# A change to a kernel

A Trainium2 kernel in Tile. Each change is traced through the code before it is run; then its result is given, and at the end why.

## The inputs

From the reference program:

~~~python
D_MODEL = 1024
BATCH = 1
SEQ = 256
DEPTH = 1
HEAD_DIM = 64
SB_HEADS = 8
DIL_GROUPS = ((128, 1), (512, 4), (2048, 16))
DIL_HEADS_PER_GROUP = 4
N_DIL_GROUPS = len(DIL_GROUPS)
DIL_HEADS = DIL_HEADS_PER_GROUP * N_DIL_GROUPS
SB_WIDTH = SB_HEADS * HEAD_DIM
DIL_WIDTH = DIL_HEADS * HEAD_DIM
DIL_OUT_WIDTH = DIL_HEADS_PER_GROUP * HEAD_DIM
IN_COLS = 3 * SB_WIDTH + 3 * DIL_WIDTH + 2 * D_MODEL
Q_BLOCK = 128
ROPE_THETA = 10000.0
PEER_HEADS = 8
PEER_NKEYS = 128
PEER_EXPERTS = PEER_NKEYS * PEER_NKEYS
PEER_QDIM = 256
PEER_HALF = PEER_QDIM // 2
PEER_TOPK = 16
PEER_TOKEN_CHUNK = 128
N_MOD = 6
EPS = 1e-6
PLE_DIM = 256
SGU_CHUNK = 128
SGU_GROUPS = 8
SGU_WIDTH = D_MODEL
SGU_GROUP_DIM = SGU_WIDTH // SGU_GROUPS
ATT_HEADS = 16
ATT_WIDTH = ATT_HEADS * HEAD_DIM
MOBA_BLOCK = 256
MOBA_TOPK = 3
Q_CHUNK = 64
REL_BUCKETS = 32
REL_MAX_DIST = 1024
D_FF = 4 * D_MODEL
SPLITS = (SGU_WIDTH, SGU_WIDTH, ATT_WIDTH, ATT_WIDTH, ATT_WIDTH, D_MODEL, D_MODEL)
def setup_inputs(seed=0):
    out = dict(first_inputs(seed))
    for name, value in second_inputs(seed + 1).items():
        if name != "x":
            out[name + "_2"] = value
    return out
def setup_inputs(seed=0):
    import zlib
    import numpy as np
    out = dict(_drawn_inputs(seed))
    spreads = {}
    factors = {'b_ada': 5.446,
     'g_mix': 8.0,
     'g_ffn': 6.124,
     'ln_v_g_2': 4.943,
     'ln_v_b_2': 8.0,
     'norm_ple_g_2': 26.278}
    for name, (base, spread) in spreads.items():
        noise = np.random.default_rng([zlib.crc32(name.encode()), seed]).standard_normal(out[name].shape)
        drawn = base * np.exp(spread * noise) if base else spread * noise
        out[name] = __import__('jax').numpy.asarray(drawn.astype(out[name].dtype))
    for name, factor in factors.items():
        out[name] = (out[name] * factor).astype(out[name].dtype)
    return out
~~~

## The kernel

This version passes the check below. Parts that the changes do not touch are left out, as marked.

~~~python
import math
from contextlib import ExitStack
import numpy as np
import concourse.bass as bass
import concourse.tile as tile
from concourse import mybir
from concourse._compat import with_exitstack
F32 = mybir.dt.float32
F32R = mybir.dt.float32r
F16 = mybir.dt.float16
U32 = mybir.dt.uint32
AF = mybir.ActivationFunctionType
OP = mybir.AluOpType
AX = mybir.AxisListType
PSUM = bass.MemoryType.PSUM
DRAM = bass.MemoryType.DRAM
P = 128
T = 256
D = 1024
KD = D // P
# ... lines 21 to 35 left out
TB = 16
WSCALE = 2.0 ** 14
class Stream:
    def __init__(self, nc, raw, hl, items):
        self.nc, self.raw, self.hl, self.items = nc, raw, hl, items
        self.tiles = {}
# ... lines 42 to 44 left out
        self.lo_pool = 0.0
# ... lines 46 to 50 left out
            t = self.raw.tile([P, 2048], F32, name="wraw")
# ... lines 52 to 59 left out
            hi = self.hl.tile([P, 2048], F32R, name="whi")
# ... lines 61 to 80 left out
    def ahead(self, n):
        while len(self.ready) < self.taken + n and self.nproc < len(self.items):
            self.process()
    def until(self, pred):
        while not pred():
            self.process()
@with_exitstack
def block_kernel(ctx: ExitStack, tc: tile.TileContext, A, out, tap=lambda *a: None):
    nc = tc.nc
    ctx.enter_context(tc.manual_schedule())
    const = ctx.enter_context(tc.tile_pool(name="const", bufs=1))
    raw = ctx.enter_context(tc.tile_pool(name="raw", bufs=RAW_BUFS))
    hlp = ctx.enter_context(tc.tile_pool(name="hl", bufs=HL_BUFS))
    psA = ctx.enter_context(tc.tile_pool(name="psA", bufs=2, space=PSUM))
    dram = ctx.enter_context(tc.tile_pool(name="dram", bufs=1, space=DRAM))
# ... lines 96 to 102 left out
    nc.sync.dma_start(vec, A["vec"])
    xT = const.tile([P, KD, T], F32, name="xT")
    nc.scalar.dma_start(xT, A["x"])
    cst = const.tile([P, NCONST], F32, name="cst")
    ones = const.tile([P, P], F32, name="ones")
    nc.vector.memset(ones, 1.0)
    ident = cst[:, C_ID:C_ID + P]
    def col(name, k=0, n=1):
        i = VEC[name] * KD + k
        return vec[:, i:i + n]
    modc = const.tile([P, 6 * KD], F32, name="modc")
    gfm = const.tile([P, KD], F32, name="gfm")
    nc.vector.tensor_mul(gfm, col("g_final", 0, KD), col("norm_mix", 0, KD))
    gsc = const.tile([P, 2 * KD], F32, name="gsc")
    scol = const.tile([P, KD], F32, name="scol")
    act_set(SET_EXP)
    nc.scalar.activation(scol, col("c", 0, KD), AF.Tanh, scale=0.5)
# ... lines 120 to 155 stand in the diff
            mains.append(("w", A[name][i], name))
    def add_at(name, i):
        mains.append(("w", A[name][i], name))
    add("w_in", 19)
    add("sbo", 2)
    for i in range(19, 23):
        add_at("w_in", i)
    add("dilo", 1)
    add("w_out", 4)
    add("pq", 8)
# ... lines 166 to 172 left out
    add("w_in2", 28)
    add("w_out2", 4)
    add_at("ff1", 0)
    for i in range(16):
        if i + 1 < 16:
            add_at("ff1", i + 1)
        add_at("ff2", i)
    add("ple", 1)
    add("gate", 4)
    items = ada[:8]
# ... lines 183 to 189 stand in the diff
    def rel_table(rp):
        if True:
            rb = rp.tile([32, 16], F32, name="rb")
            nc.gpsimd.dma_start(rb, A["rel"])
            oh = rp.tile([32, 2, 384], F32, name="ohr")
            nc.gpsimd.dma_start(oh, A["ohrel"])
            ps = psA.tile([P, 2, T], F32, name="mm")
            pv = ps.rearrange("p a b -> p (a b)")
            nc.tensor.matmul(pv[:16, 0:384], rb, oh[:, 0, :], start=True, stop=True)
            v = rp.tile([16, 384], F32, name="relv")
            nc.vector.tensor_add(v, pv[:16, 0:384], oh[:16, 1, :])
            relrow = dram.tile([16, 384], F32, name="relrow")
            nc.gpsimd.dma_start(relrow, v)
            nc.gpsimd.dma_start(spread, bass.AP(tensor=relrow.tensor, offset=relrow.offset,
                                                ap=[[384, 16], [0, P], [1, 384]]))
    def mm3(ps, pairs):
        n = len(pairs)
        for i, (lh, ll, rh, rl) in enumerate(pairs):
# ... lines 208 to 231 stand in the diff
        return ps
    def accumulate(acc, hi, lo, ah, al, first, last):
        hv, lv = (x.rearrange("p (i d) -> p i d", i=2) for x in (hi, lo))
        for d, i in ([(d, i) for d in range(8) for i in range(2)] if last else
                     [(d, i) for i in range(2) for d in range(8)]):
            ps = acc[d // 2][:, d % 2, :]
            c = slice(d * P, (d + 1) * P)
            nc.tensor.matmul(ps, hv[:, i, c], ah[:, i, :], start=first and i == 0 and d % 2 == 0, stop=False,
                             skip_group_check=True)
            nc.tensor.matmul(ps, hv[:, i, c], al[:, i, :], start=False, stop=False, skip_group_check=True)
            nc.tensor.matmul(ps, lv[:, i, c], ah[:, i, :], start=False, stop=last and i == 1, skip_group_check=True)
    def split(pool, src, shape, tag, bufs=None):
        kw = {} if bufs is None else {"bufs": bufs}
        hi = pool.tile(shape, F32R, name=tag + "h", **kw)
        lo = pool.tile(shape, F32R, name=tag + "l", **kw)
        nc.scalar.copy(hi, src)
        nc.vector.tensor_sub(lo, src, hi)
# ... lines 249 to 261 stand in the diff
    rA, rB = rv[:, 0, :], rv[:, 1, :]
    def rsqrt(pool, v, r):
        act_set(SET_LN)
        y = pool.tile([P, T], F32, name="ny")
        nc.scalar.activation(y, v, AF.Ln)
        nc.scalar.activation(y, y, AF.Exp, scale=-0.5)
        t = pool.tile([P, T], F32, name="nt")
        nc.vector.tensor_mul(t, y, y)
        nc.vector.tensor_mul(t, t, v)
        nc.vector.tensor_scalar(t, t, -0.5, 1.5, op0=OP.mult, op1=OP.add)
        nc.vector.tensor_mul(r, y, t)
    def rstd(pool, ps, r):
        v = pool.tile([P, T], F32, name="nv")
        nc.vector.tensor_scalar(v, ps, 1.0 / D, EPS, op0=OP.mult, op1=OP.add)
        rsqrt(pool, v, r)
    def new_h():
        return hpool.tile([P, KD, T], F32R, name="hh"), hpool.tile([P, KD, T], F32R, name="hlo")
    def scaled(h, k, src, g):
        nc.scalar.activation(h[0][:, k, :], src[:, k, :], AF.Identity, scale=g[:, k:k + 1])
        nc.vector.scalar_tensor_tensor(h[1][:, k, :], src[:, k, :], g[:, k:k + 1], h[0][:, k, :],
# ... lines 282 to 296 stand in the diff
                nc.vector.tensor_scalar(xn[:, k, :], xn[:, k, :], gsc[:, k:k + 1], modc[:, SH1 + k:SH1 + k + 1],
                                        op0=OP.mult, op1=OP.add)
                nc.scalar.copy(h[0][:, k, :], xn[:, k, :])
                nc.vector.tensor_sub(h[1][:, k, :], xn[:, k, :], h[0][:, k, :])
        b1 = es.enter_context(open_pool("b1", 1))
        ac = es.enter_context(open_pool("b1c", 2))
        nc.scalar.dma_start(cst, A["cst"])
        c1 = b1.tile([P, NCONST1], F32, name="c1")
        nc.scalar.dma_start(c1, A["cst1"])
        cos, sin = c1[:, K_COS:K_COS + T], c1[:, K_SIN:K_SIN + T]
        dmask = c1[:, K_DIL:].rearrange("p (t g k) -> p t g k", t=2, g=3)
        qs = b1.tile([P, 4, T], F32, name="qs")
        ks = b1.tile([P, 4, T], F32, name="ks")
        vs = b1.tile([P, 2, 512], F32, name="vs")
        vd = b1.tile([P, 2, 768], F32, name="vd")
        qd = b1.tile([P, 3, 2, T], F32, name="qd")
        kd = b1.tile([P, 3, 2, T], F32, name="kd")
        sgs = b1.tile([P, KD, T], F32, name="sgs")
        sgd = b1.tile([P, KD, T], F32, name="sgd")
        osb = [b1.tile([P, 4, T], F32R, name=n) for n in ("osh", "osl")]
        odl = [b1.tile([P, 2, T], F32R, name=n) for n in ("odh", "odl")]
        def rope(dst, ps):
            t = ac.tile([P, 4, T], F32, name="dsT")
# ... lines 320 to 325 left out
        pes = ExitStack()
        pz = pes.enter_context(tc.tile_pool(name="pz", bufs=2, space=PSUM))
        pf = pes.enter_context(tc.tile_pool(name="pf", bufs=1, space=PSUM))
# ... lines 329 to 333 left out
        def sb_z(i):
            r = slice(64 * (i % 2), 64 * (i % 2) + 64)
# ... lines 336 to 338 left out
            lL = ac.tile([P, 2, 384], F32, name="ds")
# ... lines 340 to 396 left out
        def dl_t(i, pd):
# ... lines 398 to 401 left out
            for g in range(3):
                for kt in range(t + 1):
                    nc.tensor.transpose(pt[:, j, :], s[:, g, kt * P:(kt + 1) * P], ident)
                    j += 1
            sT = ac.tile([P, 6, P], F32, name="dsT")
            nc.scalar.copy(sT[:, 0:j, :], pt[:, 0:j, :])
            dst[i] = sT
        def dl_o(i, pd):
            hh, t = divmod(i, 2)
            sT = dst.pop(i)
# ... lines 412 to 414 left out
            r = slice(64 * (hh % 2), 64 * (hh % 2) + 64)
            j, n = 0, 3 * (t + 1)
            for g in range(3):
                for kt in range(t + 1):
                    c = (4 * g + hh) * 64
                    nc.tensor.matmul(o[r, t * P:(t + 1) * P], vd[:, kt, c:c + 64], sT[:, j, :],
# ... lines 421 to 432 left out
        for u in range(2):
            ps = unit_T("w_in", h)
            nc.scalar.activation(qs[:, 2 * u:2 * u + 2, :], ps, AF.Copy, scale=0.125)
        for u in range(2):
            ps = unit_T("w_in", h)
            nc.scalar.copy(ks[:, 2 * u:2 * u + 2, :], ps)
        s = 0
        for u in range(2):
            ps = unit_tok("w_in", h)
            nc.scalar.copy(vs[:, :, u * T:(u + 1) * T], ps)
            sb_step(s)
            s += 1
        for dst_t in (qd, kd):
            for g in range(3):
                ps = unit_T("w_in", h)
# ... lines 448 to 461 stand in the diff
            def gates(dst_t):
                nonlocal s
                for u in range(4):
                    ps = unit_T("w_in", h)
                    nc.scalar.activation(dst_t[:, 2 * u:2 * u + 2, :], ps, AF.Tanh, scale=0.5)
                    dl_step(s, pd)
                    s += 1
            def gated(ps, j, gt, dst_t):
                nc.vector.scalar_tensor_tensor(dst_t[:, j:j + 2, :], gt[:, j:j + 2, :], 1.0, ps, op0=OP.add, op1=OP.mult)
            gates(sgs)
            for u in range(2):
                for x, ps in enumerate(unit_T("sbo", osb, kt=4, nt=4)):
# ... lines 474 to 479 stand in the diff
                s += 1
        mg = [hpool.tile([P, KD, T], F32R, name=n) for n in ("hh", "hlo")]
        hi, lo = ws.next("dilo")
        hv, lv = (x.rearrange("p (k n) -> p k n", k=2) for x in (hi, lo))
        for j in range(0, KD, 2):
            ps = psA.tile([P, 2, T], F32, name="mm")
            for jj in range(2):
                c = slice((j + jj) * P, (j + jj + 1) * P)
                mm3(ps[:, jj, :], [(hv[:, k, c], lv[:, k, c], odl[0][:, k, :], odl[1][:, k, :]) for k in range(2)])
            gated(ps, j, sgd, sgd)
            nc.vector.tensor_add(sgs[:, j:j + 2, :], sgs[:, j:j + 2, :], sgd[:, j:j + 2, :])
            nc.scalar.copy(mg[0][:, j:j + 2, :], sgs[:, j:j + 2, :])
            nc.vector.tensor_sub(mg[1][:, j:j + 2, :], sgs[:, j:j + 2, :], mg[0][:, j:j + 2, :])
        tap("merged", sgs)
        ws.until(adone)
        es.close()
        es = ExitStack()
# ... lines 497 to 502 stand in the diff
            for jj in range(2):
# ... lines 504 to 510 stand in the diff
    def peer():
        es = ExitStack()
        pp = es.enter_context(open_pool("pp", 1))
        p2 = es.enter_context(open_pool("p2", 2))
        rts = ExitStack()
        rt = rts.enter_context(open_pool("rt", 1, side="right"))
        sub = [rt.tile([P, 16, P], F32, name=f"sub{tt}") for tt in range(2)]
        with open_pool("s1", 1) as s1:
            keys = s1.tile([P, 16, P], F32, name="keys")
            nc.gpsimd.dma_start(keys.rearrange("p a b -> p (a b)"), A["keys"])
            qT = s1.tile([P, 16, T], F32, name="qT")
            h = new_h()
            for k in range(KD):
                y = s1.tile([P, T], F32, name="nyk", bufs=3)
                nc.vector.scalar_tensor_tensor(y, xT[:, k, :], gsc[:, KD + k:KD + k + 1], rA, op0=OP.mult, op1=OP.mult)
                sh = modc[:, SH2 + k:SH2 + k + 1]
                nc.scalar.activation(h[0][:, k, :], y, AF.Identity, bias=sh)
                nc.vector.scalar_tensor_tensor(h[1][:, k, :], y, sh, h[0][:, k, :], op0=OP.add, op1=OP.subtract)
            for u in range(8):
                ps = unit_T("pq", h)
                nc.scalar.copy(qT[:, 2 * u:2 * u + 2, :], ps)
            for tt in range(2):
                for b in range(4):
                    ps = psA.tile([P, 2, T], F32, name="mm")
                    pv = ps.rearrange("p a b -> p (a b)")
                    for j in range(4):
                        i = 4 * b + j
                        nc.tensor.matmul(pv[:, j * P:(j + 1) * P], qT[:, i, tt * P:(tt + 1) * P], keys[:, i, :],
                                         start=True, stop=True)
                    nc.scalar.copy(sub[tt][:, 4 * b:4 * b + 4, :], pv.rearrange("p (a b) -> p a b", b=P))
# ... lines 541 to 550 left out
        def top16(vals, idx, src, tmp):
            nc.vector.max(vals[:, 0:8], src)
            nc.vector.max_index(idx[:, 0:8], vals[:, 0:8], src)
# ... lines 554 to 567 left out
        def decode(tt):
            ab = rt.tile([P, 2, 128], U32, name="ab")
            pv = pos.rearrange("p a b -> p (a b)")
# ... lines 571 to 604 left out
        ras = ExitStack()
# ... lines 606 to 617 left out
        def do_u(n):
            ps = unit_T("u", h)
            (dst, _, _), = ring(2 * n, 2)
            nc.scalar.activation(dst, ps, AF.Gelu_apprx_tanh)
        def hots(g, b):
            oj = p2.tile([P, P, TB], F16, name="oj")
            c = slice(b * TB, (b + 1) * TB)
            nc.vector.tensor_tensor(oj, iota, jT[:, None, c].to_broadcast([P, P, TB]), op=OP.is_equal)
            gs = [P, GROUP, TB]
            oi = p2.tile(gs, F16, name="oi")
            nc.vector.tensor_tensor(oi, iota[:, g * GROUP:(g + 1) * GROUP, :], iT[:, None, c].to_broadcast(gs),
                                    op=OP.is_equal)
            o1 = p2.tile(gs, F16, name="o1")
# ... lines 631 to 633 left out
        gates = [(g, b) for g in range(4) for b in range(T // TB)]
        hot = {}
        def gate_step():
            g, b = gates.pop(0)
            oj, o1, oi = hot.pop((g, b)) if (g, b) in hot else hots(g, b)
            gp = pg.tile([P, 512], F32, name="g")
            for t in range(TB):
                gv = gp[:, t * GROUP:(t + 1) * GROUP]
                nc.tensor.matmul(gv, oj[:, :, t], o1[:, :, t], start=True, stop=False)
                nc.tensor.matmul(gv, oj[:, :, t], oi[:, :, t], start=False, stop=True)
            gi = gp.rearrange("p (t i) -> p i t", t=TB)
            for a, o, m in ring(g * GROUP, GROUP):
                a = a[:, :, b * TB:(b + 1) * TB]
                nc.vector.scalar_tensor_tensor(a, gi[:, o:o + m, :], 1.0 / WSCALE, a, op0=OP.mult, op1=OP.mult)
        def gate_ahead():
            if gates:
                hot[gates[0]] = hots(*gates[0])
        acc2 = [pv_.tile([P, 2, T], F32, name=f"va{j}") for j in range(4)]
        av = {}
        def v_ahead(n):
            (src, _, _), = ring(2 * n, 2)
            av[n] = split(p2, src, [P, 2, T], "av")
        def do_v(n):
            hi, lo = ws.next("v")
            ah, al = av.pop(n)
# ... lines 659 to 672 stand in the diff
                    decode(n // 8)
            if n in (10, 18):
# ... lines 675 to 681 stand in the diff
        assert len(gates) == 3 * nb
        v_ahead(0)
# ... lines 684 to 724 stand in the diff
        rows = bm.tile([P, 2 * D], F32, name="rows")
        nc.gpsimd.dma_start(rows, bass.AP(tensor=A["rows"].tensor, offset=A["rows"].offset, ap=[[0, P], [1, 2 * D]]))
        bsp = b2.tile([P, 8, P], F32, name="bsp")
        nc.gpsimd.dma_start(bsp.rearrange("p a b -> p (a b)"),
                            bass.AP(tensor=A["bsp"].tensor, offset=A["bsp"].offset, ap=[[0, P], [1, D]]))
        wsp = b2.tile([P, 8, P], F32, name="wsp")
        nc.gpsimd.dma_start(wsp, A["wsp"])
        bias = b2.tile([P, 16, T], F32, name="bias")
        nc.gpsimd.dma_start(bias, bass.AP(tensor=spread.tensor, offset=spread.offset + 127,
# ... lines 734 to 740 stand in the diff
        yb = b2.tile([P, KD, T], F32, name="yb")
# ... lines 742 to 748 stand in the diff
                    dg = ac.tile([P, P], F32, name="dg")
                    nc.vector.scalar_tensor_tensor(dg, rB[:, tt * P:(tt + 1) * P], 1.0, ident, op0=OP.mult,
                                                   op1=OP.mult, accum_out=scl[:, tt:tt + 1])
            for tt in range(2):
                nc.scalar.activation(vv[:, tt, u * T:(u + 1) * T], ps[:, tt, :], AF.Gelu_apprx_tanh,
                                     scale=scl[:, tt:tt + 1])
        for u in range(4):
            ps = unit_T("w_in2", h)
            v = slice(2 * u, 2 * u + 2)
            nc.vector.tensor_mul(ya[:, v, :], ps, rB2)
            nc.scalar.activation(ya[:, v, :], ya[:, v, :], AF.Gelu_apprx_tanh)
            for k in (2 * u, 2 * u + 1):
                nc.vector.scalar_tensor_tensor(xT[:, k, :], xT[:, k, :], col("g_final", k), rA, op0=OP.mult, op1=OP.mult)
        tap("xb", xT)
        def layer_norm(tt):
            x = vv[:, tt, :]
            stt = ac.tile([P, 2, 6], F32, name="bst")
            for i in range(2):
                nc.vector.bn_stats(stt[:, i, :], x[:, i * 512:(i + 1) * 512])
            mv = ac.tile([P, 8], F32, name="bmv")
            nc.vector.bn_aggr(mv[:, 0:2], stt)
            nc.vector.tensor_scalar(mv[:, 2:3], mv[:, 1:2], EPS, None, op0=OP.add)
            nc.scalar.activation(mv[:, 3:4], mv[:, 2:3], AF.Ln)
            nc.scalar.activation(mv[:, 3:4], mv[:, 3:4], AF.Exp, scale=-0.5)
            nc.vector.tensor_mul(mv[:, 4:5], mv[:, 3:4], mv[:, 3:4])
            nc.vector.tensor_mul(mv[:, 4:5], mv[:, 4:5], mv[:, 2:3])
            nc.vector.tensor_scalar(mv[:, 4:5], mv[:, 4:5], -0.5, 1.5, op0=OP.mult, op1=OP.add)
            nc.vector.tensor_mul(mv[:, 3:4], mv[:, 3:4], mv[:, 4:5])
            nc.vector.tensor_scalar(x, x, mv[:, 0:1], mv[:, 3:4], op0=OP.subtract, op1=OP.mult)
            nc.vector.tensor_mul(x, x, rows[:, 0:D])
            nc.vector.tensor_add(x, x, rows[:, D:2 * D])
        pes = ExitStack()
        pz = pes.enter_context(tc.tile_pool(name="pz2", bufs=2, space=PSUM))
        pf = pes.enter_context(tc.tile_pool(name="pf2", bufs=1, space=PSUM))
        def mix(g):
            ps = pf.tile([P, 2, P], F32, name="mx")
            for n in range(2):
                nc.tensor.matmul(ps[:, n, :], vv[:, n, g * P:(g + 1) * P], wsp[:, g, :], start=True, stop=True)
            t = ac.tile([P, 2, P], F32, name="mxs")
            nc.vector.tensor_add(t, ps, bsp[:, g, None, :].to_broadcast([P, 2, P]))
            yv = ya[:, g, :].rearrange("p (n t) -> p n t", n=2)
            nc.vector.tensor_mul(yv, yv, t)
        st = {}
        def at_z(i):
# ... lines 793 to 802 left out
            nc.vector.tensor_scalar(m[:, 2:4], m[:, 0:2], -1.0, None, op0=OP.mult)
# ... lines 804 to 806 left out
            nc.vector.tensor_scalar(s[:, 0:P], s[:, 0:P], m[:, 6:7], None, op0=OP.mult)
            nc.vector.tensor_scalar(s[:, P:384], s[:, P:384], m[:, 7:8], None, op0=OP.mult)
            st[i] = s
        def at_t(i):
# ... lines 811 to 814 left out
            sT = ac.tile([P, 384], F32, name="asT")
            nc.scalar.copy(sT, pt)
            st[i] = sT
        def at_o(i):
            sT = st.pop(i)
            r = slice(64 * (i % 2), 64 * (i % 2) + 64)
# ... lines 821 to 823 left out
            c = slice(64 * i, 64 * i + 64)
# ... lines 825 to 837 left out
        def fill():
            at_step(step[0])
            step[0] += 1
        for b in range(4):
            ps = unit_T("w_in2", h)
            nc.vector.scalar_tensor_tensor(qT[:, 2 * b:2 * b + 2, :], ps, 0.125, rB2, op0=OP.mult, op1=OP.mult)
# ... lines 844 to 865 stand in the diff
            nc.scalar.activation(t, t, AF.Tanh, scale=0.5)
            return t
        for u in range(4):
            t = gate(unit_T("w_in2", h), "gt")
            yv = ya[:, 2 * u:2 * u + 2, :]
            nc.vector.scalar_tensor_tensor(yv, t, 1.0, yv, op0=OP.add, op1=OP.mult)
            fill()
        tap("ya", ya)
        mg = [bm.tile([P, KD, T], F32R, name=n) for n in ("vv", "rows")]
# ... lines 875 to 882 stand in the diff
            nc.scalar.copy(mg[0][:, v, :], t)
            nc.vector.tensor_sub(mg[1][:, v, :], t, mg[0][:, v, :])
# ... lines 885 to 921 stand in the diff
                fl = ac.tile([P, 2, T], F32R, name="fl")
                nc.vector.tensor_mul(r, r, r)
                nc.scalar.copy(fh, r)
                nc.vector.tensor_sub(fl, r, fh)
                hid[n] = (fh, fl)
            def ff2(n):
                fh, fl = hid.pop(n)
# ... lines 929 to 940 stand in the diff
                nc.vector.tensor_mul(t, acc2[j // 2], rA2)
# ... lines 942 to 948 stand in the diff
        hv, lv = (x.rearrange("p (k n) -> p k n", k=2) for x in (hi, lo))
        for j in range(0, KD, 2):
            ps = psA.tile([P, 2, T], F32, name="mm")
            for jj in range(2):
# ... lines 953 to 958 stand in the diff
        pn2 = psN.tile([P, T], F32, name="ssq2")
        for u in range(4):
            ps = unit_T("gate", h)
            v = slice(2 * u, 2 * u + 2)
            t = ac.tile([P, 2, T], F32, name="gt3")
            nc.vector.tensor_mul(t, ps, rB2)
# ... lines 965 to 971 stand in the diff
        o = b3.tile([P, KD, T], F32, name="o")
        for k in range(KD):
            nc.vector.scalar_tensor_tensor(o[:, k, :], xT[:, k, :], g[:, k:k + 1], rA, op0=OP.mult, op1=OP.mult)
            if k % 2:
                nc.sync.dma_start(ov[:, k - 1:k + 1, :], o[:, k - 1:k + 1, :])
# ... lines 977 to 985 stand in the diff
def _wide(w, kt, n):
    r, c = w.shape
    a = w.reshape(r // (kt * P), kt, P, c // n, n).transpose(0, 3, 2, 1, 4)
    return np.ascontiguousarray(a).reshape(-1, P, kt * n)
def _vec8(v):
    return np.ascontiguousarray(np.asarray(v).reshape(-1, P).T)
def _consts():
    i = np.arange(P)
    c = np.zeros((P, NCONST), np.float32)
    c[:, C_ID:C_ID + P] = np.eye(P)
    c[:, C_NTRI:C_NTRI + P] = np.where(i[:, None] > i[None, :], -1.0, 0.0)
# ... lines 997 to 1000 left out
    c1 = np.zeros((P, NCONST1), np.float32)
    half = 32
    inv = np.float32(10000.0) ** (-np.arange(half, dtype=np.float32) / np.float32(half))
    ang = np.arange(T, dtype=np.float32)[:, None] * inv[None, :]
    c1[:, K_COS:K_COS + T] = np.tile(np.cos(ang).T, (4, 1))
    c1[:, K_SIN:K_SIN + T] = np.tile(np.sin(ang).T, (4, 1))
    m = np.full((P, 2, 3, T), NEG, np.float32)
    s = np.arange(T)
    for tt in range(2):
        t = tt * P + i
        for g, (w, r) in enumerate(((128, 1), (512, 4), (2048, 16))):
            d = t[:, None] - s[None, :]
            m[:, tt, g][(d >= 0) & (d <= w) & (d % r == 0)] = 0.0
    c1[:, K_DIL:] = m.reshape(P, -1)
    dist = 255 - np.arange(384)
    n = np.maximum(dist, 0)
    nf = np.maximum(n, 16).astype(np.float32)
    large = 16 + (np.log(nf / np.float32(16)) / np.float32(math.log(1024 / 16)) * np.float32(16)).astype(np.int32)
    b = np.where(n < 16, n, np.minimum(large, 31))
    oh = np.zeros((32, 2, 384), np.float32)
    oh[b, 0, np.arange(384)] = 1.0
    oh[:, 0, dist < 0] = 0.0
    oh[:, 1, dist < 0] = NEG
    return c, c1, oh
def _pack(i):
    f = {k: np.asarray(v) for k, v in i.items()}
    a = {}
    a["x"] = np.ascontiguousarray(f["x"][0].T.reshape(KD, P, T).transpose(1, 0, 2))
    a["p"] = np.ascontiguousarray(f["p_2"][0, 0].T.reshape(2, P, T).transpose(1, 0, 2))
# ... lines 1030 to 1036 stand in the diff
        return x.transpose(0, 1, 3, 2, 4).reshape(D, 768)
    a["w_in"] = _cols(np.concatenate([w[:, :1536], halves(1536), halves(2304), w[:, 3072:]], axis=1))
    a["sbo"] = _wide(f["w_sb_o"][0], 4, 512)
    a["dilo"] = _wide(f["w_dil_o"][0], 2, 1024)
    a["w_out"] = _cols(f["w_out"][0])
    a["pq"] = _cols(f["w_pq"][0])
    a["keys"] = np.ascontiguousarray(f["peer_keys"][0].reshape(16, P, P).transpose(2, 0, 1)).reshape(P, -1)
# ... lines 1044 to 1050 left out
    parts.append(w[:, 5120:])
    a["w_in2"] = _cols(np.concatenate(parts, axis=1))
    a["w_out2"] = _cols(f["w_out_2"][0])
    a["ff1"] = _cols(f["w_ff1_2"][0])
# ... lines 1055 to 1057 left out
    a["rel"] = np.ascontiguousarray(f["rel_bias_2"])
    a["rows"] = np.concatenate([f["ln_v_g_2"][0], f["ln_v_b_2"][0]])
    a["bsp"] = np.ascontiguousarray(f["b_sgu_spatial_2"][0].reshape(-1))
    a["wsp"] = np.ascontiguousarray(f["w_sgu_spatial_2"][0].transpose(2, 0, 1))
    a["cst"], a["cst1"], a["ohrel"] = _consts()
    return a
def kernel(**inputs):
# ... lines 1065 to 1075 left out
    return np.ascontiguousarray(y.transpose(1, 0, 2).reshape(D, T).T).reshape(1, T, D)
~~~

## The check

Each version is built for the chip and then run in the instruction-level simulator with its race detector on. The run must end, and the outputs must be finite and agree with the reference within bounds. A version can fail by a data race, a semaphore race, a deadlock, NaN or inf, wrong values, a read of memory that it has not written, or a refusal by the build. The simulator fills memory that was never written with NaN and refuses most reads of bytes that still belong to an earlier tile. Tile gives a tile its slot at its first write; tiles of one tag take their slots in the order in which the code first writes them, while other ready work may be reordered; a deadlock over slots is found when the kernel is built.

## Change 1, to the kernel above

~~~diff
--- before.py
+++ after.py
@@ -120,36 +120,38 @@
     nc.vector.scalar_tensor_tensor(scol, scol, 1.0, col("c", 0, KD), op0=OP.add, op1=OP.mult)
     nc.vector.tensor_scalar(scol, scol, 0.5, None, op0=OP.mult)
     SH1, SC1, GT1, SH2, SC2, GT2 = (i * KD for i in range(6))
-    ada_done = [0, 0, 0]
+    ada_done = [0] * 6
     hpool = ctx.enter_context(tc.tile_pool(name="hpool", bufs=1))
     adap = ExitStack()
     ap_pool = adap.enter_context(tc.tile_pool(name="adap", bufs=1))
-    acc = ap_pool.tile([P, 2048], F32, name="adacc")
-    def ada_step(part, k):
+    acc = ap_pool.tile([P, D], F32, name="adacc")
+    acc0 = [acc, ap_pool.tile([P, D], F32, name="adacc2")]
+    def ada_step(part, kk):
         def fn(t):
-            if k == 0:
-                nc.vector.tensor_scalar(acc, t, scol[:, 0:1], None, op0=OP.mult)
-            else:
-                nc.vector.scalar_tensor_tensor(acc, t, scol[:, k:k + 1], acc, op0=OP.mult, op1=OP.add)
+            acc = acc0[part % 2]
+            for k in (2 * kk, 2 * kk + 1):
+                w = t[:, (k % 2) * D:(k % 2 + 1) * D]
+                if k == 0:
+                    nc.vector.tensor_scalar(acc, w, scol[:, 0:1], None, op0=OP.mult)
+                else:
+                    nc.vector.scalar_tensor_tensor(acc, w, scol[:, k:k + 1], acc, op0=OP.mult, op1=OP.add)
             ada_done[part] += 1
-            if k == KD - 1:
+            if kk == 3:
                 ps = psA.tile([P, 2, T], F32, name="mm")
                 pv = ps.rearrange("p a b -> p (a b)")
-                for j in range(16):
+                for j in range(KD):
                     nc.tensor.matmul(pv[:, j:j + 1], acc[:, j * P:(j + 1) * P], ones[:, 0:1],
                                      start=True, stop=True)
-                c0 = part * 16
-                nc.vector.tensor_add(modc[:, c0:c0 + 16], pv[:, 0:16], col("b_ada", c0, 16))
-                if part == 0:
-                    nc.vector.tensor_scalar(gsc[:, 0:KD], modc[:, SC1:SC1 + KD], 1.0, None, op0=OP.add)
+                m = modc[:, part * KD:(part + 1) * KD]
+                nc.vector.tensor_add(m, pv[:, 0:KD], col("b_ada", part * KD, KD))
                 if part == 1:
-                    nc.vector.tensor_scalar(modc[:, GT1:GT1 + KD], modc[:, GT1:GT1 + KD], 0.5, None, op0=OP.mult)
+                    nc.vector.tensor_scalar(gsc[:, 0:KD], m, 1.0, None, op0=OP.add)
                 if part == 2:
-                    nc.vector.scalar_tensor_tensor(gsc[:, KD:], modc[:, SC2:SC2 + KD], 1.0, col("g_ffn", 0, KD),
-                                                   op0=OP.add, op1=OP.mult)
+                    nc.vector.tensor_scalar(m, m, 0.5, None, op0=OP.mult)
+                if part == 4:
+                    nc.vector.scalar_tensor_tensor(gsc[:, KD:], m, 1.0, col("g_ffn", 0, KD), op0=OP.add, op1=OP.mult)
         return fn
-    ada = [("ada", A["w_ada"][k * P:(k + 1) * P, p * 2048:(p + 1) * 2048], ada_step(p, k))
-           for p in range(3) for k in range(KD)]
+    ada = [("ada", A["w_ada"][4 * p + kk], ada_step(p, kk)) for p in range(6) for kk in range(4)]
     mains = []
     def add(name, n):
         for i in range(n):
@@ -183,7 +185,7 @@
     rest = ada[8:]
     for i, m in enumerate(mains):
         items.append(m)
-        if rest and i >= 1:
+        if rest and i % 3 != 2:
             items.append(rest.pop(0))
     ws = Stream(nc, raw, hlp, items)
     spread = dram.tile([16, P, 384], F32, name="spread")
@@ -208,24 +210,39 @@
             nc.tensor.matmul(ps, lh, rh, start=i == 0, stop=False)
             nc.tensor.matmul(ps, lh, rl, start=False, stop=False)
             nc.tensor.matmul(ps, ll, rh, start=False, stop=i == n - 1)
-    def unit_T(name, h, kt=KD, nt=2):
+    def mm3k(ps, pairs_of):
+        for k in range(KD):
+            for j in range(2):
+                (lh, ll, rh, rl) = pairs_of(j, k)
+                nc.tensor.matmul(ps[:, j, :], lh, rh, start=k == 0 and j == 0, stop=False, skip_group_check=True)
+                nc.tensor.matmul(ps[:, j, :], lh, rl, start=False, stop=False, skip_group_check=True)
+                nc.tensor.matmul(ps[:, j, :], ll, rh, start=False, stop=k == KD - 1, skip_group_check=True)
+    def unit_T(name, h, kt=KD, nt=2, by_k=False):
         hi, lo = ws.next(name)
         hv = hi.rearrange("p (k n) -> p k n", k=kt)
         lv = lo.rearrange("p (k n) -> p k n", k=kt)
         res = []
         for j in range(0, nt, 2):
             ps = psA.tile([P, 2, T], F32, name="mm")
+            if by_k:
+                mm3k(ps, lambda jj, k: (hv[:, k, jj * P:(jj + 1) * P], lv[:, k, jj * P:(jj + 1) * P],
+                                        h[0][:, k, :], h[1][:, k, :]))
+                return ps
             for jj in range(2):
                 c = (j + jj) * P
                 mm3(ps[:, jj, :], [(hv[:, k, c:c + P], lv[:, k, c:c + P], h[0][:, k, :], h[1][:, k, :])
                                    for k in range(kt)])
             res.append(ps)
         return res if len(res) > 1 else res[0]
-    def unit_tok(name, h):
+    def unit_tok(name, h, by_k=False):
         hi, lo = ws.next(name)
         hv = hi.rearrange("p (k n) -> p k n", k=KD)
         lv = lo.rearrange("p (k n) -> p k n", k=KD)
         ps = psA.tile([P, 2, T], F32, name="mm")
+        if by_k:
+            mm3k(ps, lambda tt, k: (h[0][:, k, tt * P:(tt + 1) * P], h[1][:, k, tt * P:(tt + 1) * P],
+                                    hv[:, k, :], lv[:, k, :]))
+            return ps
         for tt in range(2):
             s = slice(tt * P, (tt + 1) * P)
             mm3(ps[:, tt, :], [(h[0][:, k, s], h[1][:, k, s], hv[:, k, :], lv[:, k, :]) for k in range(KD)])
@@ -249,13 +266,20 @@
         return hi, lo
     def open_pool(name, bufs, **kw):
         return tc.tile_pool(name=name, bufs=bufs, reuse_waits="tile", **kw)
-    def ssq(pool, ps, src, first, last, scale=None):
-        sq = pool.tile([P, 2, T], F32, name="sq", bufs=2)
+    def squares(pool, src, scale=None):
+        sq = pool.tile([P, 2, T], F32, name="sq")
         if scale is None:
             nc.scalar.activation(sq, src, AF.Square)
         else:
             for j in range(2):
                 nc.scalar.activation(sq[:, j, :], src[:, j, :], AF.Square, scale=scale[:, j:j + 1])
+        return sq
+    def ssum2(ps, a, b, first, last):
+        for j in range(2):
+            nc.tensor.matmul(ps[:, 0, :], ones, a[:, j, :], start=first and j == 0, stop=last and j == 1,
+                             skip_group_check=True)
+            nc.tensor.matmul(ps[:, 1, :], ones, b[:, j, :], start=False, stop=last and j == 1, skip_group_check=True)
+    def ssum(ps, sq, first, last):
         for j in range(2):
             nc.tensor.matmul(ps, ones, sq[:, j, :], start=first and j == 0, stop=last and j == 1)
     rv = const.tile([P, 2, T], F32, name="rv")
@@ -282,15 +306,16 @@
                                        op0=OP.mult, op1=OP.subtract)
     def block1():
         es = ExitStack()
-        with open_pool("np", 1) as np_, open_pool("psN", 1, space=PSUM) as psN:
+        with open_pool("np", 1) as np_, open_pool("psN", 1, space=PSUM) as psN, \
+                open_pool("npq", 2) as nq:
             ps = psN.tile([P, T], F32, name="ssq")
             for j in range(0, KD, 2):
-                ssq(np_, ps, xT[:, j:j + 2, :], j == 0, j == KD - 2)
+                ssum(ps, squares(nq, xT[:, j:j + 2, :]), j == 0, j == KD - 2)
             rstd(np_, ps, rA)
             xn = np_.tile([P, KD, T], F32, name="xn")
             for k in range(KD):
                 nc.vector.scalar_tensor_tensor(xn[:, k, :], xT[:, k, :], col("g_mix", k), rA, op0=OP.mult, op1=OP.mult)
-            ws.until(lambda: ada_done[0] == KD)
+            ws.until(lambda: ada_done[1] == 4)
             ws.ahead(1)
             h = new_h()
             for k in range(KD):
@@ -448,14 +473,13 @@
                 rope(dst_t[:, g], ps)
                 sb_step(s)
                 s += 1
-        rel_table(b1)
         for u in range(3):
             ps = unit_tok("w_in", h)
             nc.scalar.copy(vd[:, :, u * T:(u + 1) * T], ps)
             sb_step(s)
             s += 1
         pes.close()
-        adone = lambda: all(n == KD for n in ada_done)
+        adone = lambda: all(n == 4 for n in ada_done)
         act_set(SET_EXP)
         with tc.tile_pool(name="pd", bufs=1, space=PSUM) as pd:
             s = 0
@@ -474,6 +498,7 @@
                     gated(ps, 4 * u + 2 * x, sgs, sgs)
                 dl_step(s, pd)
                 s += 1
+            rel_table(b1)
             gates(sgd)
             while s < 10:
                 dl_step(s, pd)
@@ -497,6 +522,7 @@
         ac = es.enter_context(open_pool("np", 2))
         psN = es.enter_context(open_pool("psN", 1, space=PSUM))
         pn = psN.tile([P, T], F32, name="ssq")
+        sqs = []
         for u in range(4):
             ps = unit_T("w_out", mg)
             v = slice(2 * u, 2 * u + 2)
@@ -504,7 +530,10 @@
                 j = 2 * u + jj
                 nc.vector.scalar_tensor_tensor(xT[:, j, :], ps[:, jj, :], modc[:, GT1 + j:GT1 + j + 1], xT[:, j, :],
                                                op0=OP.mult, op1=OP.add)
-            ssq(ac, pn, xT[:, v, :], u == 0, u == 3)
+            sqs.append(squares(ac, xT[:, v, :]))
+            if u:
+                ssum(pn, sqs.pop(0), u == 1, False)
+        ssum(pn, sqs.pop(0), False, True)
         rstd(ac, pn, rA)
         tap("x1", xT)
         es.close()
@@ -659,14 +688,16 @@
             accumulate(acc2, hi, lo, ah, al, n == 0, n == nu - 1)
         nb = T // TB
         gu = GROUP // 2
-        ws.lo_pool = 0.75
+        ws.lo_pool = 1.0
         for n in range(2 * gu):
-            if n >= 19:
-                while len(gates) > 4 * nb - min(nb, -(-(n - 18) * nb // (2 * gu - 20))):
-                    gate_step()
-                    if n < 2 * gu - 1:
-                        gate_ahead()
+            due = 4 * nb - min(nb, -(-(n - 18) * nb // (2 * gu - 20))) if n >= 19 else 4 * nb
+            if len(gates) > due:
+                gate_step()
+                gate_ahead()
             do_u(n)
+            if len(gates) > due:
+                gate_step()
+                gate_ahead()
             if n < 16:
                 topk(n // 8, n % 8)
                 if n % 8 == 7:
@@ -675,7 +706,7 @@
                 turn(n // 16)
             if n == 18:
                 rts.close()
-                rb = es.enter_context(open_pool("rb", 1, side="right"))
+                rb = ras.enter_context(open_pool("rb", 1, side="right"))
                 rings.append(rb.tile([P, RING_B, T], F32, name="ringB"))
                 ws.lo_pool = 0.2
                 gate_ahead()
@@ -684,41 +715,59 @@
         ws.lo_pool = 0.0
         for n in range(nu):
             g, i = divmod(n, gu)
-            while len(gates) > max(0, (3 - g) * nb - min(nb, -(-(i + 1) * nb // (gu - 1)))):
+            due = max(0, (3 - g) * nb - min(nb, i + 1 + (i >= 8)))
+            if len(gates) > due:
                 gate_step()
             if n + 1 < nu:
                 v_ahead(n + 1)
             do_v(n)
             gate_ahead()
+            if len(gates) > due:
+                gate_step()
+                gate_ahead()
             if n + 2 * gu < nu:
                 do_u(n + 2 * gu)
         pgs.close()
         ras.close()
         h = new_h()
-        with open_pool("psN", 1, space=PSUM) as psN, open_pool("np", 2) as p2:
-            p1 = psN.tile([P, T], F32, name="ssq")
-            pb = psN.tile([P, T], F32, name="ssqb")
-            for j in range(KD):
-                nc.vector.scalar_tensor_tensor(xT[:, j, :], acc2[j // 2][:, j % 2, :], modc[:, GT2 + j:GT2 + j + 1],
-                                               xT[:, j, :], op0=OP.mult, op1=OP.add)
-                scaled(h, j, xT, gfm)
-                if j % 2:
-                    v = slice(j - 1, j + 1)
-                    ssq(p2, p1, xT[:, v, :], j == 1, j == KD - 1)
-                    ssq(p2, pb, xT[:, v, :], j == 1, j == KD - 1, col("g_final", j - 1, 2))
-            tap("x2", xT)
-            rstd(p2, p1, rA)
-            v = p2.tile([P, T], F32, name="nv")
+        end = ExitStack()
+        psN = end.enter_context(open_pool("psN", 1, space=PSUM, side="right"))
+        np_ = end.enter_context(open_pool("npe", 1, side="right"))
+        nq = end.enter_context(open_pool("npq", 4, side="right"))
+        pn = psN.tile([P, 2, T], F32, name="ssq")
+        sqs = []
+        for j in range(KD):
+            nc.vector.scalar_tensor_tensor(xT[:, j, :], acc2[j // 2][:, j % 2, :], modc[:, GT2 + j:GT2 + j + 1],
+                                           xT[:, j, :], op0=OP.mult, op1=OP.add)
+            scaled(h, j, xT, gfm)
+            if j % 2:
+                v = slice(j - 1, j + 1)
+                sqs.append((squares(nq, xT[:, v, :]), squares(nq, xT[:, v, :], col("g_final", j - 1, 2))))
+            if j in (3, 5):
+                a, b = sqs.pop(0)
+                ssum2(pn, a, b, j == 3, False)
+        tap("x2", xT)
+        es.close()
+        def factors():
+            while sqs:
+                a, b = sqs.pop(0)
+                ssum2(pn, a, b, False, not sqs)
+            rstd(np_, pn[:, 0, :], rA)
+            v = np_.tile([P, T], F32, name="nv")
             nc.vector.tensor_mul(v, rA, rA)
-            nc.vector.tensor_mul(v, v, pb)
+            nc.vector.tensor_mul(v, v, pn[:, 1, :])
             nc.vector.tensor_scalar(v, v, 1.0 / D, EPS, op0=OP.mult, op1=OP.add)
-            rsqrt(p2, v, rB)
+            rsqrt(np_, v, rB)
             nc.vector.tensor_mul(rB, rB, rA)
-        es.close()
-        return h
-    def block2(h):
+            end.close()
+        return h, factors
+    def block2(h, factors):
         es = ExitStack()
         bm = es.enter_context(open_pool("bm", 1))
+        vv = bm.tile([P, 2, D], F32, name="vv")
+        ps0 = unit_tok("w_in2", h, by_k=True)
+        factors()
+        ps1 = unit_tok("w_in2", h)
         e2 = ExitStack()
         b2 = e2.enter_context(open_pool("b2", 1))
         ac = e2.enter_context(open_pool("b2c", 2))
@@ -734,7 +783,6 @@
                                           ap=[[383, P], [P * 384, 16], [1, T]]))
         nc.gpsimd.tensor_mul(wsp, wsp, cst[:, None, C_TRIL:C_TRIL + P].to_broadcast([P, 8, P]))
         ya = b2.tile([P, KD, T], F32, name="ya")
-        vv = bm.tile([P, 2, D], F32, name="vv")
         qT = b2.tile([P, KD, T], F32, name="qT")
         kT = b2.tile([P, KD, T], F32, name="kT")
         va = b2.tile([P, 2, D], F32, name="va")
@@ -742,7 +790,7 @@
         scl = b2.tile([P, 2], F32, name="scl")
         rB2 = rB[:, None, :].to_broadcast([P, 2, T])
         for u in range(4):
-            ps = unit_tok("w_in2", h)
+            ps = (ps0, ps1)[u] if u < 2 else unit_tok("w_in2", h)
             if u == 0:
                 act_set(SET_GELU)
                 for tt in range(2):
@@ -844,22 +892,25 @@
             if b == 0:
                 act_set(SET_LN)
                 layer_norm(0)
+            else:
+                fill()
+            if b > 1:
+                mix(4 * b - 8)
+                mix(4 * b - 7)
+            ps = unit_T("w_in2", h)
+            nc.vector.tensor_mul(kT[:, 2 * b:2 * b + 2, :], ps, rB2)
+            if b == 0:
                 layer_norm(1)
                 act_set(SET_EXP)
             else:
                 fill()
             if b > 1:
-                for g in range(4 * b - 8, 4 * b - 4):
-                    mix(g)
-            ps = unit_T("w_in2", h)
-            nc.vector.tensor_mul(kT[:, 2 * b:2 * b + 2, :], ps, rB2)
-            if b:
-                fill()
+                mix(4 * b - 6)
+                mix(4 * b - 5)
             ps = unit_tok("w_in2", h)
             for tt in range(2):
                 nc.scalar.activation(va[:, tt, b * T:(b + 1) * T], ps[:, tt, :], AF.Identity, scale=scl[:, tt:tt + 1])
-            if b:
-                fill()
+            fill()
         def gate(ps, name):
             t = ac.tile([P, 2, T], F32, name=name)
             nc.vector.tensor_mul(t, ps, rB2)
@@ -875,8 +926,6 @@
         for u in range(4):
             t = gate(unit_T("w_in2", h), "gt")
             fill()
-            if u == 3:
-                fill()
             v = slice(2 * u, 2 * u + 2)
             nc.vector.scalar_tensor_tensor(t, t, 1.0, yb[:, v, :], op0=OP.add, op1=OP.mult)
             nc.vector.tensor_add(t, t, ya[:, v, :])
@@ -885,37 +934,35 @@
         assert step[0] == 18
         tap("yb", yb)
         e2.close()
-        ac = es.enter_context(open_pool("np", 2))
+        pes.close()
+        tail(mg)
+        es.close()
+    def tail(mg):
+        es = ExitStack()
+        b3 = es.enter_context(open_pool("b3", 1))
+        ac = es.enter_context(open_pool("b3c", 3))
+        psN = es.enter_context(open_pool("psN", 1, space=PSUM))
+        pf_in = b3.tile([P, 2, T], F32, name="pin")
+        nc.gpsimd.dma_start(pf_in, A["p"])
+        ph = split(b3, pf_in, [P, 2, T], "ph")
+        pn = psN.tile([P, T], F32, name="ssq")
         h = new_h()
-        psN = pes.enter_context(open_pool("psN", 1, space=PSUM))
-        pn = psN.tile([P, T], F32, name="ssq")
+        sqs = []
         for u in range(4):
             ps = unit_T("w_out2", mg)
             v = slice(2 * u, 2 * u + 2)
             nc.vector.scalar_tensor_tensor(xT[:, v, :], ps, 0.5, xT[:, v, :], op0=OP.mult, op1=OP.add)
             for k in (2 * u, 2 * u + 1):
                 scaled(h, k, xT, col("norm_ffn", 0, KD))
-            ssq(ac, pn, xT[:, v, :], u == 0, u == 3)
-        rstd(ac, pn, rA)
-        nc.vector.tensor_mul(rA, rA, rA)
+            sqs.append(squares(ac, xT[:, v, :]))
+            if u:
+                ssum(pn, sqs.pop(0), u == 1, False)
         tap("x3", xT)
-        pes.close()
-        es.close()
-        return h
-    def tail(h):
-        es = ExitStack()
-        b3 = es.enter_context(open_pool("b3", 1))
-        ac = es.enter_context(open_pool("b3c", 3))
-        pf_in = b3.tile([P, 2, T], F32, name="pin")
-        nc.gpsimd.dma_start(pf_in, A["p"])
-        ph = split(b3, pf_in, [P, 2, T], "ph")
-        psN = es.enter_context(open_pool("psN", 1, space=PSUM))
-        pn = psN.tile([P, T], F32, name="ssq")
         with tc.tile_pool(name="pff", bufs=1, space=PSUM) as pff:
             acc2 = [pff.tile([P, 2, T], F32, name=f"fa{j}") for j in range(4)]
             hid = {}
             def ff1(n):
-                ps = unit_T("ff1", h)
+                ps = unit_T("ff1", h, by_k=n == 0)
                 r = ac.tile([P, 2, T], F32, name="fr")
                 nc.scalar.activation(r, ps, AF.Relu)
                 fh = ac.tile([P, 2, T], F32R, name="fh")
@@ -929,12 +976,16 @@
                 hi, lo = ws.next("ff2")
                 accumulate(acc2, hi, lo, fh, fl, n == 0, n == 15)
             ff1(0)
+            ssum(pn, sqs.pop(0), False, True)
+            rstd(ac, pn, rA)
+            nc.vector.tensor_mul(rA, rA, rA)
             for n in range(16):
                 if n + 1 < 16:
                     ff1(n + 1)
                 ff2(n)
             h = new_h()
             rA2 = rA[:, None, :].to_broadcast([P, 2, T])
+            pn = psN.tile([P, T], F32, name="ssq")
             for j in range(0, KD, 2):
                 v = slice(j, j + 2)
                 t = ac.tile([P, 2, T], F32, name="fr")
@@ -942,7 +993,9 @@
                 nc.vector.tensor_add(xT[:, v, :], xT[:, v, :], t)
                 for k in (j, j + 1):
                     scaled(h, k, xT, col("norm_ple", 0, KD))
-                ssq(ac, pn, xT[:, v, :], j == 0, j == KD - 2)
+                sqs.append(squares(ac, xT[:, v, :]))
+                if len(sqs) > 2:
+                    ssum(pn, sqs.pop(0), j == 4, False)
         tap("x4", xT)
         pj = b3.tile([P, KD, T], F32, name="pj")
         hi, lo = ws.next("ple")
@@ -953,6 +1006,9 @@
                 c = slice((j + jj) * P, (j + jj + 1) * P)
                 mm3(ps[:, jj, :], [(hv[:, k, c], lv[:, k, c], ph[0][:, k, :], ph[1][:, k, :]) for k in range(2)])
             nc.scalar.activation(pj[:, j:j + 2, :], ps, AF.Copy, scale=0.5)
+        while sqs:
+            ssum(pn, sqs[0], False, len(sqs) == 1)
+            sqs.pop(0)
         rstd(ac, pn, rB)
         rB2 = rB[:, None, :].to_broadcast([P, 2, T])
         act_set(SET_EXP)
@@ -965,7 +1021,10 @@
             nc.scalar.activation(t, t, AF.Tanh, scale=0.5)
             nc.vector.scalar_tensor_tensor(t, t, 1.0, pj[:, v, :], op0=OP.add, op1=OP.mult)
             nc.vector.tensor_add(xT[:, v, :], xT[:, v, :], t)
-            ssq(ac, pn2, xT[:, v, :], u == 0, u == 3)
+            sqs.append(squares(ac, xT[:, v, :]))
+            if u:
+                ssum(pn2, sqs.pop(0), u == 1, False)
+        ssum(pn2, sqs.pop(0), False, True)
         rstd(ac, pn2, rA)
         g = col("norm_final", 0, KD)
         ov = out
@@ -977,9 +1036,7 @@
         es.close()
     block1()
     adap.close()
-    h = peer()
-    h = block2(h)
-    tail(h)
+    block2(*peer())
 def _cols(w):
     k, n = w.shape
     return np.ascontiguousarray(w.reshape(k // P, P, n // 256, 256).transpose(2, 1, 0, 3)).reshape(n // 256, P, -1)
@@ -1030,7 +1087,8 @@
     vs = [f["c"][0], f["g_mix"][0], f["g_ffn"][0], f["g_final"], f["norm_mix_g_2"][0], f["norm_ffn_g_2"][0],
           f["norm_ple_g_2"][0], f["norm_final_g_2"], f["b_ada"][0]]
     a["vec"] = np.concatenate([_vec8(v) for v in vs], axis=1)
-    a["w_ada"] = np.ascontiguousarray(f["w_ada"][0])
+    w = f["w_ada"][0].reshape(4, 2, P, 6, D).transpose(3, 0, 2, 1, 4)
+    a["w_ada"] = np.ascontiguousarray(w).reshape(24, P, 2 * D)
     w = f["w_in"][0]
     def halves(c0):
         x = w[:, c0:c0 + 768].reshape(D, 3, 4, 2, 32)
~~~

### Trace

1. Hunks in order.
   - ada: six parts of four units, accumulators `adacc`/`adacc2` of [P, D], `modc`, `gsc`, psA "mm".
   - stream order: `i % 3 != 2`.
   - `mm3k`, `by_k`: two halves of one PSUM bank interleaved by k.
   - `ssq` becomes `squares`, `ssum`, `ssum2`; tag "sq" takes its pool's bufs.
   - block1: pool `npq`, wait on `ada_done[1] == 4`; `rel_table` moved into the `pd` section; w_out sums delayed by one.
   - peer: `lo_pool` 1.0, gate schedule, `rb` moved to `ras`.
   - peer end: pools on the right side, kept open across the return; `factors()`.
   - block2: `ps0`, `ps1` before `b2`; attention fills and mixes re-spaced.
   - tail: takes `mg`, does w_out2, delays its sums.
   - packing of `w_ada`.

2. ada data. `reshape(4, 2, P, 6, D).transpose(3, 0, 2, 1, 4)` makes unit 4p+kk hold, on partition r, rows kk*256+r and kk*256+128+r of part p's columns. The step reads `t[:, (k % 2) * D:(k % 2 + 1) * D]` with `scol[:, k:k + 1]`, k = 2kk, 2kk+1. First trip (p=0, kk=0): k=0 initialises, k=1 adds. Last (kk=3): k=6, 7, then eight N=1 matmuls fill `pv[:, 0:8]`. Parts follow SH1, SC1, GT1, SH2, SC2, GT2; the fixups at parts 1, 2, 4 are SC1, GT1, SC2. The bias is `col("b_ada", part * KD, KD)`, written to `part * KD`. All agree.

3. Does h read `modc` too early? The first eight items are parts 0 and 1; `ws.until(lambda: ada_done[1] == 4)` issues both, so SH1 and `gsc[:, 0:KD]` are written before use. The other 16 units fall at i = 0, 1, 3, 4, ..., 21, 22. `dilo` is main 25 (19+2+4 precede it), so all are queued before `ws.until(adone)`. Part 2 reuses `adacc` after part 0's matmuls, which Tile orders as a write after a read. `adap` closes after block1, after the last use.

4. `mm3k`. The tile is 2*256*4 = 2048 bytes, one bank. Only k=0, j=0's first matmul has `start`. The Trainium skill (PSUM page) says the start clears bits over the whole bank in the written quadrants, and a later matmul without it overwrites where the bit is clear. So half 1's first matmul overwrites and the next adds; at k=3 and k=7 both halves add. No second start clears half 0. In `unit_tok` the operands are (h hi, h lo, weight hi, weight lo), the same products as `mm3`; in `unit_T` weight and h change places correctly. Both give [128, 256]. `by_k` is called only with kt=8, nt=2.

5. `ssum2` has the same form: a[0] starts, b[0] overwrites the cleared half, a[1] and b[1] add. DVE afterwards reads `pn[:, 0, :]` and `pn[:, 1, :]` in separate instructions, one PSUM operand each.

6. Could "sq" slots deadlock in peer's `npq`, bufs 4? j=1 takes 2, j=3 takes 2, then pair 1 is summed. j=5 reuses pair 1's slots and pair 2 is summed; j=7 reuses those. Pairs 3 and 4 wait for `factors`, where `not sqs` is False and then True. Every reuse follows the releasing matmul in code order. w_out with 2 slots: u=2 needs u=0's slot, released at u=1. Tail has 3: in the second series j=4 pops the first (start), j=6 the second, and the while loop does two with the stop on the last. `sqs` is empty before each series, since the earlier leftover is popped after `ff1(0)`. Closed.

7. Gate counts: GROUP=32 (TB*GROUP fills 512), gu=16, nb=16, 64 gates. Due steps at n=19..30 total 2, 3, 4, 6, 7, 8, 10, 11, 12, 14, 15, 16: at most two more each trip, and the loop offers exactly two. 64-16=48 meets `assert len(gates) == 3 * nb`. Group 0's 32 entries were written by do_u 0..15, and the second `turn` is at n=18, ahead of the first step at n=19.

8. Second loop: i=0 asks 1, i=7 asks 8, i=8 asks 10 (two steps, one each side of `do_v`), i=14 asks 16. At i=15 `v_ahead(n+1)` reads the next group, finished at i=14. For n=16 the gates are group 2's; do_u has reached 47, its last unit. In group 3 gates are empty and due is 0. Where no step runs, `gate_ahead` rewrites the same key with fresh tiles; the old ones only have their writes to finish, so two slots suffice.

9. `lo_pool = 1.0`: the lines using it are left out. The printed lines show only the value going from 0.75 to 1.0; nothing printed refuses it.

10. Lifetimes at peer's end. The last `ringB` use precedes `ras.close()`. PSUM then holds psA 2 banks, acc2 4, `pn` 1, within 8. `es.close()` comes after acc2's last read; `pn`, nq and np_ stay open until `end.close()` in `factors`, after their last reads. In `np_` (bufs 1) the second "nv", "ny" and "nt" follow the last reads of the first ones. Left-side `bm` opens meanwhile without disturbing the right side.

11. `ps0` and `ps1` hold both psA slots. Is another "mm" tile demanded before they are read? Only ada steps, `rel_table` and unit calls use psA; ada is exhausted, and the next unit call is at u=2, after both were consumed. `scl` comes from rB, written in `factors` before. `vv` is allocated before its first write. Stream order (v units 0 and 1 first) is unchanged.

12. `rel_table(b1)`: b1 is open; both sbo tiles have been consumed by `gated`; `spread` is written long before `bias` reads it.

13. Fills: b=0 gives 1, b=1..3 three each, so 10; two gate loops of 4 make 18, matching the assert. Head 0 needs q and k chunk 0 from b=0. At b=2 head 4 uses chunk 2, written at b=1; at b=3 heads 7, 8, 9 use chunks 3 and 4. At u=3 step 17 precedes the `yb[:, 6:8]` read. The body of `at_step` is left out; 16 heads in 18 steps fits a lag of two. Mixes: b=2 does 0..3, b=3 does 4..7, after both layer norms. `layer_norm(1)` runs before `act_set(SET_EXP)`, so Ln still has its set.

14. Tail: `pes.close()` frees the attention PSUM; then psA 2, psN at most 2, `pff` 4 make 8 banks. `mg` lives in bm, closed after tail. SBUF holds bm 16 KiB, b3 about 22, b3c about 39; b2 alone printed 64 KiB plus b2c and bm, so no growth shows there. rA is squared after `ff1(0)`, but `ff1` never reads it; `rA2` is formed after the loop. The second "ssq" tile waits on the first rstd's read, already issued. Relu under the EXP set is safe: the Trainium skill (ScalarE page) says relu is in every set.

15. Weighing: nothing found fails. The riskiest access is half 1 of `mm3k`, closed by `start=k == 0 and j == 0`. Remaining doubt is in unseen lines: `lo_pool` at 1.0 and right-side PSUM pools. Forecast: it passes.

Verdict before the run: it passes the check (chance of passing: 85 in 100).

### Result

The version passed the check.

## Why change 1 passed

A near version deadlocked:

~~~text
DeadlockException: Deadlock detected!
Tile whi_2290 (needed by I-2292, InstTensorCopy from kernel.py::62) is waiting for a slot of tag 'whi' (without tag= or offset=, a tile's tag is its name) of pool 'hl' (bufs=3); all of that tag's slots are held by whi_2135, whi_2206, whi_2280.
Tile wraw_2294 (needed by I-2295, InstDMACopy from kernel.py::52) is waiting for a slot of tag 'wraw' (without tag= or offset=, a tile's tag is its name) of pool 'raw' (bufs=4); all of that tag's slots are held by wraw_2204, wraw_2210, wraw_2284, wraw_2288.
If the tiles on a line above must be live at the same time, raise bufs= for their tag or give some of them another tag.
[cut]
~~~

From that version to this one:

~~~diff
--- before.py
+++ after.py
@@ -186,5 +186,5 @@
     for i, m in enumerate(mains):
         items.append(m)
-        if rest and i % 2 == 0:
+        if rest and i % 3 != 2:
             items.append(rest.pop(0))
     ws = Stream(nc, raw, hlp, items)
~~~

The easiest place to break is the item order. `ws.until(adone)` keeps calling `process()` until every ada unit is done, and it takes no weights on the way. `adone` now needs 24 units: eight from `items = ada[:8]` and 16 from `rest`.

With `if rest and i % 3 != 2:` the 16 fall at i = 0, 1, 3, 4, ... 21, 22. `dilo` is main 25 and is taken just before the wait, so all 24 units are already processed and the wait pulls in no further main.

In the near version `i % 2 == 0` placed them at i = 0, 2, ... 30. Thirteen precede `dilo`; three follow mains 26, 28 and 30. By the end of the wait mains 26 to 30, five in all (four of `w_out`, one of `pq`), would therefore have to be processed, and their takers come only after it.

The message gives pool `hl` as `bufs=3` for `whi`, with all three held and a fourth tile waiting. `wraw` is full behind it. Which mains the named tiles belong to is not printed; likely `w_out`. The rule, from the code and the message: the wait may not need more untaken mains than `whi` has slots. Before change 1, `i >= 1` put the last unit at i = 16.

On a chip. No chip run of this version is shown, and a pass in the simulator leaves that open.

The trace in hindsight. The forecast was right. Step 3 decided it: units at i = 0, 1, 3, 4 up to 21, 22, `dilo` at 25, "so all are queued before `ws.until(adone)`". The recount agrees, and it is the very line the near version differed in. The step did not count the `whi` slots at stake, and the last step ranked `mm3k` as riskiest instead of this order.

Step 11 has one false sentence: besides ada steps, `rel_table` and unit calls, the `dilo` loop, the key scores in `peer` and the `ple` loop also take `psA` "mm" tiles. None of these lies between `ps0` and the unit call at u=2, so the conclusion of the step stands. Steps 9 and 13 rested on left-out lines (the use of `lo_pool`, the lag of `at_step`). The pass settles both for the check, as well as the right-side PSUM pools of the last step.

To carry over. When prefetched work is interleaved into a stream and a wait drains that work without taking the main items, count the index of its last unit against the mains taken by then, and compare any excess with the slots of the stream's tag.
